# Two-layer adaLN transformer with attention, Fourier mixing, dense and routed feed-forward

A Trainium2 kernel in Tile, and a series of changes to it. Each change is traced through the code, then its result is given.

The opening block loads the tokens and the first conditioning weights, transposes the tokens into `xT`, and spreads the reciprocal norms over all partitions in the PSUM tile `psb`. For each of eight chunks, `limbs` splits the weights into two parts on the scalar and vector engines, `on_pe` multiplies them by the conditioning vector, `columns` writes `mod[0]` and `A1`, and `normed` writes the scaled and shifted activations. `prods` feeds those activations, chunk by chunk, into four projection accumulators whose weights come from `Stream`. Later blocks run the mixers, the dense feed-forward and the routed experts from the same kind of streamed weight parts. Tile pools with a fixed number of slots per tag hold every buffer; the dependencies recorded in code order, and the release of a slot after its tile's last access, order the engines.

## The inputs

The reference program's inputs, by name, type and shape:

~~~text
x: float32 [1, 256, 1024]
c: float32 [1, 1024]
ctx: float32 [1, 256, 1024]
c_ctx: float32 [1024]
w_mod: float32 [2, 1024, 6144]
b_mod: float32 [2, 6144]
norm1_g: float32 [2, 1024]
norm2_g: float32 [2, 1024]
w_in: float32 [2, 1024, 3328]
sink: float32 [2, 8]
w_fourier: float32 [2, 512, 1024]
w_attn: float32 [2, 512, 1024]
w_out: float32 [2, 1024, 1024]
w_gate_d: float32 [1, 1024, 2816]
w_up_d: float32 [1, 1024, 2816]
w_down_d: float32 [1, 2816, 1024]
w_router: float32 [1, 1024, 8]
w_gate_e: float32 [1, 8, 1024, 3584]
w_up_e: float32 [1, 8, 1024, 3584]
w_down_e: float32 [1, 8, 3584, 1024]
final_g: float32 [1024]
~~~

## The kernel

This version passes the check below. Parts that the changes do not touch are left out, as marked.

~~~python
import itertools
from contextlib import ExitStack
import numpy as np
import concourse.bass as bass
import concourse.tile as tile
from concourse import mybir
from concourse._compat import with_exitstack
from concourse.masks import make_identity
F32 = mybir.dt.float32
F32R = mybir.dt.float32r
I32 = mybir.dt.int32
AF = mybir.ActivationFunctionType
OP = mybir.AluOpType
AX = mybir.AxisListType
PSUM = bass.MemoryType.PSUM
D = 1024
KC = D // 128
TL = 256
TC = 256
T2 = TL + TC
GRID_W = 64
NG = 4
NH = 8
NKV = 2
HD = 64
OFF_Q = 512
OFF_K = 1024
OFF_V = 1152
OFF_G = 1280
IN_W = 3328
FF_D = 2816
NE = 8
FF_E = 3584
NMOD = 6
EPS = 1e-6
NEG = -1e30
ROPE_BASE = 10000.0
# ... lines 38 to 55 left out
N_SPLIT = 2
PACE = ({"attn": 0.75, "mod": 0.3}, {"attn": 0.5})
LAG = (9, 20)
N_HLB = 5
NT_ = 3
NTAB = 2 * 256 + 256 + 1024
def ap_of(t, off, pat):
    return bass.AP(tensor=t.tensor, offset=t.offset + off, ap=pat)
@with_exitstack
def hybrid_kernel(ctx, tc, x, c, ctx_in, c_ctx, w_mod, b_mod, norm1_g, norm2_g, w_in, sink, w_fourier,
# ... lines 66 to 68 left out
    V, A, P_, G, S = nc.vector, nc.scalar, nc.tensor, nc.gpsimd, nc.sync
    dbg = dbg or {}
    def dump(name, ap):
        if name in dbg:
            S.dma_start(dbg[name], ap)
    const = ctx.enter_context(tc.tile_pool(name="const", bufs=1))
    rawp = ctx.enter_context(tc.tile_pool(name="raw", bufs=2))
# ... lines 76 to 82 left out
    def step(q):
        while bgq[q]:
            try:
                next(bgq[q][0])
                return True
            except StopIteration:
                bgq[q].pop(0)
        return False
    def tick(n=1):
        for _ in range(n):
            ticks[0] += 1
            for q in ("attn", "mod"):
                credit[q] += pace[q]
                if credit[q] >= 1.0:
                    credit[q] -= 1.0
                    step(q)
    def drain(q):
        while step(q):
            ticks[0] += 1
    def need(l, unit):
        while done.get((l, unit)) is None and step("mod"):
            pass
    class Stream:
# ... lines 106 to 118 left out
        def load(self):
            if self.loaded == len(self.units):
                return
            n, parts = self.units[self.loaded]
            pool, tag = next(self.slots)
            t = pool.tile([128, 8, 256], F32, name="raw", tag=tag)
            k0 = 0
            for ap, nk in parts:
                S.dma_start(t[:, k0:k0 + nk, :], ap)
                k0 += nk
            self.raw[self.loaded] = t
            self.loaded += 1
        def split(self):
# ... lines 132 to 137 left out
            h = self.hlp.tile([128, 8, 128], F32R, name="wh", tag="wh")
            lo = self.hlp.tile([128, 8, 128], F32R, name="wl", tag="wl")
# ... lines 140 to 152 left out
        def ahead(self):
            self.low()
            while self.split_n < min(self.next + self.look, len(self.halves)):
                self.split()
        def take(self):
            while self.split_n <= self.next:
                self.split()
            if self.split_n == self.next + 1:
                self.low()
            r = self.limb.pop(self.next)
            self.next += 1
            return r
    def wcols(w, off_rows, n, c0, width):
        return ap_of(w, off_rows * width + c0, [[width, 128], [128 * width, n], [1, 256]])
    def mm3(stream, ps, wh, wl, ks, acts, start=True, stop=True):
        n = len(ks)
        for i, k in enumerate(ks):
# ... lines 170 to 175 left out
    cvec = const.tile([128, KC, 2], F32, name="cvec")
    cld = const.tile([128, 2, KC], F32, name="cld")
    S.dma_start(cld[:, 0, :], ap_of(c, 0, [[KC, 128], [1, KC]]))
    S.dma_start(cld[:, 1, :], ap_of(c_ctx, 0, [[KC, 128], [1, KC]]))
    ident = const.tile([128, 128], F32, name="ident")
    make_identity(nc, ident)
    ones = const.tile([128, 128], F32, name="ones")
    G.memset(ones, 1.0)
    one_col = const.tile([128, 15], F32, name="one_col")
    G.memset(one_col, 0.0)
    G.memset(one_col[:, 7:8], 1.0)
    mhalf = const.tile([128, 4], F32, name="mhalf")
    G.memset(mhalf, -0.5)
    A.activation(cvec.rearrange("p k v -> p v k"), cld, AF.Silu)
    xT = const.tile([128, KC, T2], F32, name="xT")
    mod = [const.tile([128, 48, 2], F32, name=f"mod{l}") for l in range(2)]
    cols = const.tile([128, 128], F32, name="cols")
    A1 = const.tile([128, KC, 2], F32, name="A1")
    A2 = const.tile([128, KC, 2], F32, name="A2")
    ga = const.tile([128, KC, 2], F32, name="ga")
    sink_b = const.tile([128, 16], F32, name="sink_b")
    v4 = const.tile([128, 4], F32, name="v4")
    rstd = const.tile([128, 4], F32, name="rstd")
    ss4 = const.tile([128, 4], F32, name="ss4")
    ssq = const.tile([128, 2, 2], F32, name="ssq")
# ... lines 201 to 203 left out
    def adaln_units(ps_pool, todo, raw_at, nraw, acc_at, nacc, queue, rows=None, may=None):
        total, first, nv0 = sum(t[2] for t in todo), todo[0], todo[0][2]
        gathered = [0, None]
        def finish(l, u, nv, acc):
            if rows:
                while may and not may():
                    yield
                if gathered[1] is None:
                    gathered[1] = ps_pool.tile([8, 512], F32, name="psr", tag="s", bufs=2)
# ... lines 213 to 218 left out
                if gathered[0] == total:
# ... lines 220 to 223 left out
                    pt = ps_pool.tile([128, 4, nu, nv], F32, name="psm", tag="t", bufs=NT_)
# ... lines 225 to 236 left out
            ps = ps_pool.tile([128, 4, 2], F32, name="psm", tag="t", bufs=NT_)
# ... lines 238 to 245 left out
            yield
        def load(i):
            l, u, nv = todo[i // 8]
            r = raw_at(i)
            queue.dma_start(r, ap_of(w_mod, l * D * NMOD * D + (i % 8) * NMOD * D + u * 512,
                                 [[KC * NMOD * D, 128], [1, 512]]))
            return r
# ... lines 253 to 282 left out
    def scale_cols(dst, l, chunk, gcol, nv):
        V.scalar_tensor_tensor(dst[:, :, :nv], mod[l][:, chunk * 8:chunk * 8 + 8, :nv], 1.0,
                               gcol[:, :, None].to_broadcast([128, 8, nv]), op0=OP.add, op1=OP.mult)
    def gate_cols(l, chunk, factor, nv):
        V.tensor_scalar(ga[:, :, :nv], mod[l][:, chunk * 8:chunk * 8 + 8, :nv], factor, None, op0=OP.mult)
    def make_rstd(src, t0, nt):
        sl = slice(t0, t0 + nt)
        V.tensor_scalar(v4[:, sl], src, 1.0 / D, EPS, op0=OP.mult, op1=OP.add)
        G.tensor_tensor(rstd[:, sl], v4[:, sl], mhalf[:, sl], op=OP.pow)
    def sum_squares(ch, ssum, q, lo, hi):
        if ch == 0:
            A.activation(ssum[:, lo:hi], xT[:, ch, lo:hi], AF.Square)
            return
        A.activation(q, xT[:, ch, lo:hi], AF.Square)
        V.tensor_tensor(ssum[:, lo:hi], ssum[:, lo:hi], q, op=OP.add)
    def stats(ssum, v, ps_pool):
        ps = ps_pool.tile([128, 2], F32, name="pst", tag="t", bufs=NT_)
        for t in range(2):
            c0 = (2 * v + t) * 128
            P_.matmul(ps[:, t:t + 1], ssum[:, c0:c0 + 128], ones[:, 0:1], start=True, stop=True)
        make_rstd(ps, 2 * v, 2)
    class Norm:
        def __init__(self, scale, shift, ring, dg, ps_pool, limbs=None, keep=None, tb=NT_):
            self.scale, self.shift, self.ring, self.dg = scale, shift, ring, dg
            self.limbs, self.keep, self.t, self.n = limbs, keep, {}, 0
            self.psb = ps_pool.tile([128, 512], F32, name="psb", tag="t", bufs=tb)
        def begin(self, v):
            dg = self.dg[:, 2 * v:2 * v + 2, :]
            V.tensor_tensor(dg, ident[:, None, :].to_broadcast([128, 2, 128]),
                            rstd[:, 2 * v:2 * v + 2, None].to_broadcast([128, 2, 128]), op=OP.mult)
            P_.matmul(self.psb[:, v * 256:(v + 1) * 256], ones, dg.rearrange("p t i -> p (t i)"),
                      start=True, stop=True)
            self.a(0, v)
            self.a(1, v)
# ... lines 317 to 341 left out
    def two(n, nk, acts):
        w = [stream.take(), stream.take()]
        ps = [psA.tile([128, 512], F32, name="psp", tag="mm", bufs=3) for _ in range(2)]
# ... lines 345 to 355 left out
    def tail(nk, acts, done_with, hooks):
        w = [stream.take() for _ in range(3)]
        ps = [psA.tile([128, 512], F32, name="psp", tag="mm", bufs=3) for _ in range(3)]
# ... lines 359 to 373 left out
    def pair(stream, psA, hh, hl, norm=None, hooks={}):
        w = [stream.take(), stream.take()]
        ps = [psA.tile([128, 512], F32, name="psp", tag="mm", bufs=3) for _ in range(2)]
# ... lines 377 to 392 left out
    def attention(l, nt, sb, ps_pool, QS, QS_at, KK, VV, o_out, prog):
        items = [(j, t, a) for j in range(NH // 2) for t in range(nt) for a in range(2)]
        Pt, PT, o32, rest = {}, {}, {}, []
        def keys(t):
            return (0, 512) if t < 2 else (256, 512)
        def ready(i):
            return i >= len(items) or QS_at.get(2 * items[i][0] + items[i][2], 1 << 30) <= ticks[0]
        def scores(i):
# ... lines 401 to 407 left out
            ps = ps_pool.tile([128, 512], F32, name="pss", tag="s", bufs=2)
# ... lines 409 to 414 left out
            st = sb.tile([128, 8], F32, name="st", tag="st", bufs=6)
# ... lines 416 to 420 left out
        def exps(i):
            if i >= len(items):
                return
            ps, st, n, snk = Pt[i]
            p = sb.tile([128, 512], F32, name="p", tag="p", bufs=4)
            A.activation(p[:, :n], ps[:, :n], AF.Exp, bias=st[:, 1:2], accum_out=st[:, 2:3])
            A.activation(st[:, 3:4], snk, AF.Exp, bias=st[:, 1:2])
            Pt[i] = p, st, n
        def divide(i):
            if not 0 <= i < len(items):
                return
            p, st, n = Pt[i]
            V.tensor_tensor(st[:, 4:5], st[:, 2:3], st[:, 3:4], op=OP.add)
            V.reciprocal(st[:, 5:6], st[:, 4:5])
            V.tensor_scalar(p[:, :n], p[:, :n], st[:, 5:6], None, op0=OP.mult)
        def flip(i):
# ... lines 437 to 439 left out
            if a == 0:
                PT[j, t] = [sb.tile([128, 4, 2, 128], F32R, name=nm, tag="pT", bufs=4) for nm in ("pTh", "pTl")]
            hi, lo = PT[j, t]
            pt = ps_pool.tile([128, 4, 128], F32, name="ptr", tag="t", bufs=NT_)
# ... lines 444 to 449 left out
        def values(j, t):
# ... lines 451 to 453 left out
            po = ps_pool.tile([128, 256], F32, name="po", tag="t", bufs=NT_)
# ... lines 455 to 458 left out
            if t == 0:
                o32[j] = sb.tile([128, nt * 128], F32, name="o32", tag="o32", bufs=1)
            half = sb.tile([64, 256], F32, name="half", tag="rr", bufs=2)
# ... lines 462 to 497 left out
    def fourier_first(streams, sb, ps_pool, u, nab):
        r = []
        for s in range(streams):
            ps = ps_pool.tile([128, 2, 256], F32, name="psab", tag="mm", bufs=3)
# ... lines 502 to 504 left out
            ab = sb.tile([128, 2, 256], F32, name="ab", tag="ab", bufs=nab)
# ... lines 506 to 509 left out
    def fourier_second(abs_, g, ps_pool, f_out):
        for s, ab in enumerate(abs_):
            ps = ps_pool.tile([128, 512], F32, name="psf", tag="mm", bufs=3)[:, :256]
# ... lines 513 to 521 left out
        def win(c0):
            return (8, [(ap_of(w_in, base + c0, [[IN_W, 128], [128 * IN_W, 8], [1, 256]]), 8)])
        def sq(w, rows, c0):
            return ap_of(w, l * rows * D + c0, [[D, 128], [128 * D, rows // 128], [1, 256]])
# ... lines 526 to 534 left out
    PARTS = ((0, 8), (8, 16), (16, 22))
    def dense_units():
        us = []
        for a, b in PARTS:
            for j in range(a, b, 2):
                for w in (w_gate_d, w_up_d):
                    us.append((8, [(ap_of(w, j * 128, [[FF_D, 128], [128 * FF_D, 8], [1, 256]]), 8)]))
            for f2 in range(4):
                us.append((b - a, [(ap_of(w_down_d, a * 128 * D + f2 * 256,
                                          [[D, 128], [128 * D, b - a], [1, 256]]), b - a)]))
        return us
    tabp = A_st.enter_context(tc.tile_pool(name="tabp", bufs=1))
    four_c = tabp.tile([128, 256], F32, name="four_c")
    masks = tabp.tile([128, 2, 128], F32R, name="masks")
    ident_r = tabp.tile([128, 128], F32R, name="ident_r")
    tab = []
    def load_tab():
        tab.clear()
        for i, o_ in enumerate((0, 768, 1280)):
            tab.append(tabp.tile([128, 512], F32, name=f"tab{i}", tag="tab", bufs=3))
            S.dma_start(tab[i], ap_of(tabs, o_, [[NTAB, 128], [1, 512]]))
    rope = lambda i: tab[0][:, i * 256:(i + 1) * 256]
    four_t = lambda a, k: tab[1 + a][:, k * 256:(k + 1) * 256]
    hlp = A_st.enter_context(tc.tile_pool(name="hl", bufs=4))
    rA = A_st.enter_context(tc.tile_pool(name="rA", bufs=2))
    hh0 = rA.tile([128, KC, T2], F32R, name="hh", tag="r16")
    hl0 = rA.tile([128, KC, T2], F32R, name="hl", tag="r16")
    psA = A_st.enter_context(tc.tile_pool(name="psA", bufs=2, space=PSUM))
    with ExitStack() as st:
        ld = st.enter_context(tc.tile_pool(name="ld", bufs=1))
        rows = ld.tile([128, 128], F32, name="rows")
        mraw, part, hx, xin, early, early_w = {}, {}, {}, {}, [], []
        big = lambda nm: ld.tile([128, 2048], F32, name=nm, tag="big", bufs=4)
        def mload(c):
            mraw[c] = big("mraw").rearrange("p (k n) -> p k n", k=8)
            for i in range(2):
                S.dma_start(mraw[c][:, :, i * 128:(i + 1) * 128],
                            ap_of(w_mod, i * D + c * 128, [[KC * NMOD * D, 128], [NMOD * D, 8], [1, 128]]))
        def xload(s):
            src = (x, ctx_in)[s]
            xin[s] = big("xin").rearrange("p (t n) -> p t n", t=2)
            S.dma_start(xin[s], ap_of(src, 0, [[D, 128], [128 * D, 2], [1, D]]))
        tx = ld.tile([128, KC, T2], F32, name="tx")
        c4 = ld.tile([128, KC, 4], F32R, name="c4")
        A.activation(c4[:, :, 0:2], cvec, AF.Copy)
        V.tensor_tensor(c4[:, :, 2:4], cvec, c4[:, :, 0:2].bitcast(F32), op=OP.subtract)
        both = ld.tile([4, 2], F32, name="both")
        V.tensor_tensor(both, ident[0:4, 0:2], ident[0:4, 2:4], op=OP.add)
        def limbs(c, eng):
            part[c] = []
            for i in range(2):
                h = ld.tile([128, 4, 256], F32R, name="mh", tag="mh", bufs=4)
                lo = ld.tile([128, 4, 256], F32R, name="ml", tag="ml", bufs=4)
                src = mraw[c][:, 4 * i:4 * i + 4, :]
                A.activation(h, src, AF.Copy)
                eng.tensor_tensor(lo, src, h.bitcast(F32), op=OP.subtract)
                part[c].append((h, lo))
        def on_pe(c):
            ps = hx["g", c] = psA.tile([4, 256], F32, name="psg", tag="t", bufs=NT_)
            for kc in range(8):
                for z, w in enumerate(part[c][kc // 4]):
                    P_.matmul(ps, c4[:, kc, :], w[:, kc % 4, :], start=(kc == 0 and z == 0), stop=(kc == 7 and z == 1))
        def columns(c):
            rw = ld.tile([4, 256], F32, name="rw", tag="rw", bufs=2)
            A.activation(rw, hx.pop(("g", c)), AF.Copy)
            pc = psA.tile([128, 2, 2], F32, name="psm", tag="t", bufs=NT_)
            for i in range(2):
                P_.matmul(pc[:, i, :], rw[:, i * 128:(i + 1) * 128], both, start=True, stop=True)
            to_mod(c, pc)
        def on_dve(c, k0=0, k1=8):
            if k0 == 0:
                part[c] = [ld.tile([128, 256], F32, name="acc", tag=f"acc{v}", bufs=1) for v in range(2)]
            for kc in range(k0, k1):
                for v in range(2):
                    sc, acc = cvec[:, kc, v:v + 1], part[c][v]
                    if kc == 0:
                        V.tensor_scalar(acc, mraw[c][:, kc, :], sc, None, op0=OP.mult)
                    else:
                        V.scalar_tensor_tensor(acc, mraw[c][:, kc, :], sc, acc, op0=OP.mult, op1=OP.add)
        def dve_cols(c):
            pc = psA.tile([128, 2, 2], F32, name="psm", tag="t", bufs=NT_)
            for i in range(2):
                for v in range(2):
                    P_.matmul(pc[:, i, v:v + 1], part[c][v][:, i * 128:(i + 1) * 128], ones[:, 0:1],
                              start=True, stop=True)
            to_mod(c, pc)
        def to_mod(c, pc):
            for i in range(2):
                j = i * 8 + c
                V.tensor_tensor(mod[0][:, j, :], pc[:, i, :], bcol(0)[:, j:j + 1].to_broadcast([128, 2]), op=OP.add)
            V.scalar_tensor_tensor(A1[:, c, :], mod[0][:, 8 + c, :], 1.0, g1col(0)[:, c:c + 1].to_broadcast([128, 2]),
                                   op0=OP.add, op1=OP.mult)
        def x_in(s):
            for t in range(2):
                junk = tx[:, 2 * t:2 * t + 2, :].rearrange("p a b -> p (a b)")
                A.activation(junk, xin[s][:, t, :], AF.Square, accum_out=ss4[:, 2 * s + t:2 * s + t + 1])
                for q in range(2):
                    pt = psA.tile([128, 4, 128], F32, name="pt", tag="s", bufs=2)
                    for k in range(4):
                        P_.transpose(pt[:, k, :], xin[s][:, t, (4 * q + k) * 128:(4 * q + k + 1) * 128], ident)
                    t0 = s * 256 + t * 128
                    dst = xT[:, 4 * q:4 * q + 4, t0:t0 + 128]
                    if q == 0 or s == 0:
                        V.tensor_copy(dst, pt)
                    else:
                        A.activation(dst, pt, AF.Copy)
            make_rstd(ss4[:, 2 * s:2 * s + 2], 2 * s, 2)
        def over_tokens(v):
            if v == 0:
                hx["psb"] = psA.tile([128, 512], F32, name="psb", tag="mm", bufs=3)
            dg = ld.tile([128, 2, 128], F32, name="dg", tag="dg", bufs=2)
            V.tensor_tensor(dg, ident[:, None, :].to_broadcast([128, 2, 128]),
                            rstd[:, 2 * v:2 * v + 2, None].to_broadcast([128, 2, 128]), op=OP.mult)
            P_.matmul(hx["psb"][:, v * 256:(v + 1) * 256], ones, dg.rearrange("p t i -> p (t i)"),
                      start=True, stop=True)
        def scaled_x(c0, c1, eng):
            for c in range(c0, c1):
                if eng is G and "sbb" not in hx:
                    hx["sbb"] = ld.tile([128, 512], F32, name="sbb", tag="sbb", bufs=1)
                    A.activation(hx["sbb"], hx["psb"], AF.Copy)
                eng.tensor_tensor(tx[:, c, :], xT[:, c, :], hx.get("sbb", hx["psb"]), op=OP.mult)
        def normed(c, eng):
            t2 = ld.tile([128, 512], F32, name="t2", tag="t2", bufs=2)
            for v in range(2):
                vs = slice(v * 256, (v + 1) * 256)
                eng.tensor_scalar(t2[:, vs], tx[:, c, vs], A1[:, c, v:v + 1], mod[0][:, c, v:v + 1],
                                  op0=OP.mult, op1=OP.add)
                A.activation(hh0[:, c, vs], tx[:, c, vs], AF.Identity, bias=mod[0][:, c, v:v + 1],
                             scale=A1[:, c, v:v + 1])
            V.tensor_tensor(hl0[:, c, :], t2, hh0[:, c, :].bitcast(F32), op=OP.subtract)
        def take():
            early_w.append(stream.take())
            early.append(psA.tile([128, 512], F32, name="psp", tag="mm", bufs=3) if len(early) < 3 else
                         psA.tile([128, 512], F32, name="psq", tag="s", bufs=2))
        def prods(tiles, chunks):
            for i in tiles:
                wh, wl = early_w[i]
                for k in chunks:
                    P_.matmul(early[i], wh[:, k, :], hh0[:, k, :], start=(k == 0), stop=False)
                    P_.matmul(early[i], wl[:, k, :], hh0[:, k, :], start=False, stop=False)
                    P_.matmul(early[i], wh[:, k, :], hl0[:, k, :], start=False, stop=(k == KC - 1))
        def small():
            S.dma_start(rows[0:96, :], ap_of(b_mod, 0, [[128, 96], [1, 128]]))
            S.dma_start(rows[96:112, :], ap_of(norm1_g, 0, [[128, 16], [1, 128]]))
            S.dma_start(rows[112:128, :], ap_of(norm2_g, 0, [[128, 16], [1, 128]]))
        def gain_cols():
            pr = psA.tile([128, 128], F32, name="pr", tag="t", bufs=NT_)
            P_.transpose(pr, rows, ident)
            V.tensor_copy(cols, pr)
        def make_masks():
            V.tensor_copy(ident_r, ident)
            mk = ld.tile([128, 2, 128], F32, name="mk")
            G.memset(mk, 0.0)
            G.affine_select(out=mk[:, 0, :], in_=mk[:, 0, :], pattern=[[-1, 128]], base=0,
                            channel_multiplier=1, compare_op=OP.is_ge, fill=NEG)
            G.affine_select(out=mk[:, 1, :], in_=mk[:, 1, :], pattern=[[1, 128]], base=0,
                            channel_multiplier=-1, compare_op=OP.is_ge, fill=NEG)
            V.tensor_copy(masks, mk)
        stream = Stream(mixer_units(0) + dense_units() + mixer_units(1), hlp, 3, 0)
        xload(0)
        small()
        xload(1)
        mload(0)
        mload(1)
        stream.load()
        x_in(0)
        gain_cols()
        over_tokens(0)
        x_in(1)
        mload(2)
        mload(3)
        over_tokens(1)
        limbs(0, V)
        scaled_x(0, 1, V)
        on_pe(0)
        limbs(1, V)
        columns(0)
        scaled_x(1, 8, G)
        take()
        take()
        normed(0, V)
        for c in range(1, KC + 2):
            if c == 2:
                stream.load()
            if c + 3 < KC:
                mload(c + 3)
            if c == 4:
                load_tab()
                S.dma_start(four_c, ap_of(tabs, 512, [[NTAB, 128], [1, 256]]))
                S.dma_start(sink_b, ap_of(sink, 0, [[0, 128], [1, 16]]))
            if c + 1 < KC:
                limbs(c + 1, V)
            if c < KC:
                on_pe(c)
            if c > 1 and c - 2 < KC:
                prods((0, 1), (c - 2,))
            if c == 4:
                take()
                take()
                prods((2, 3), (0, 1))
            if c < KC:
                columns(c)
                normed(c, V)
            if c >= 4 and c - 2 < KC:
                prods((2, 3), (c - 2,))
        make_masks()
    dump("xT", xT)
    def mixer(l, limbs, r16, psk, psv, when_mixed=None, when_merging=None, pre=()):
        n = T2 if l == 0 else TL
        hh, hl = limbs
        attn_st = ExitStack()
        def proj(nn):
            wh, wl = stream.take()
            ps = psA.tile([128, 512], F32, name="psp", tag="mm", bufs=3)
            mm3(stream, ps[:, :nn], wh, wl, range(8), [(hh[:, k, :nn], hl[:, k, :nn]) for k in range(8)])
            return ps
        pre = list(pre)
        lp = mixer_st[l].enter_context(tc.tile_pool(name=f"lp{l}", bufs=1))
        at = attn_st.enter_context(tc.tile_pool(name=f"attn{l}", bufs=1))
        KK = [[at.tile([128, T2], F32R, name=f"kk{kv}{i}") for i in range(2)] for kv in range(NKV)]
        VV = at.tile([128, 4, NKV, 128], F32R, name="VV")
        QS = {}
        def rotate(dst, ps, nn, scale):
            raw = at.tile([128, 256], F32, name="rraw", tag="rr", bufs=2)
            sh = at.tile([128, 256], F32, name="rsh", tag="rr", bufs=2)
            A.activation(raw, ps[:, :256], AF.Copy, scale=scale)
            if nn > 256:
                A.activation(dst[:, 256:nn], ps[:, 256:nn], AF.Copy, scale=scale)
            V.stream_shuffle(sh, raw, [(j + 16) % 32 for j in range(32)])
            V.tensor_tensor(raw, raw, rope(0), op=OP.mult)
            V.tensor_tensor(sh, sh, rope(1), op=OP.mult)
            V.tensor_tensor(dst[:, :256], raw, sh, op=OP.add)
        def q_tile(j):
            ps = pre.pop(0) if pre else proj(n)
            q = lp.tile([128, 512], F32, name="q", tag=f"q{j % 2}", bufs=1)
            rotate(q, ps, n, 0.125)
            pending.append(lambda: q_limbs(j, q))
        def q_limbs(j, q):
            for a in range(2):
                QS_at[2 * j + a] = ticks[0] + LAG[l]
                s_ = QS[2 * j + a] = at.tile([128, n], F32R, name="qs", tag="qs", bufs=4)
                me, ot = slice(a * 64, a * 64 + 64), slice(64 - a * 64, 128 - a * 64)
                A.activation(s_[me, :], q[me, :n], AF.Copy)
                V.tensor_tensor(s_[ot, :], q[me, :n], s_[me, :].bitcast(F32), op=OP.subtract)
        def settle():
            while pending:
                pending.pop(0)()
        QS_at, pending = {}, []
        kt = lp.tile([128, T2], F32, name="kt", tag="q0", bufs=1)
        rotate(kt, psk, T2, 1.0)
        vt = lp.tile([128, T2], F32, name="vt", tag="q1", bufs=1)
        A.activation(vt, psv, AF.Copy)
        for kv in range(NKV):
            hi, lo = KK[kv]
            src = slice(kv * 64, kv * 64 + 64)
            for d in (src, slice(64 - kv * 64, 128 - kv * 64)):
# ... lines 791 to 794 left out
        pv = psA.tile([128, 4, NKV, 64], F32, name="pv", tag="t", bufs=NT_)
# ... lines 796 to 800 left out
        ft = r16.tile([128, 2, 4, n], F32R, name="ft", tag="ro")
        o = r16.tile([128, 2, 4, n], F32R, name="o", tag="ro")
# ... lines 803 to 805 left out
        U, AB = {}, {}
        def u_tile(g):
            ps = proj(n)
            U[g] = lp.tile([128, 512], F32, name="U", tag="U", bufs=2)
            A.activation(U[g][:, :n], ps[:, :n], AF.Copy)
            settle()
        def first(g):
            AB[g] = fourier_first(n // 256, lp, psA, U.pop(g), 2)
        def second(g):
            fourier_second(AB.pop(g), g, psA, ft)
        def late_q(j):
            while prog["scores"] < 2 * (j - 1) * (n // 128):
                ticks[0] += 1
                step("attn")
            q_tile(j)
# ... lines 821 to 833 left out
        def gate(pool, tag, bufs, width=512):
            ps = proj(n)
            t = pool.tile([128, width], F32, name="th", tag=tag, bufs=bufs)
            A.activation(t[:, :n], ps[:, :n], AF.Tanh, scale=0.5)
            return t
        def halves(src):
            for k in range(2):
                wh, wl = stream.take()
                for i in range(2):
                    ps = psA.tile([128, 512], F32, name="psp", tag="mm", bufs=3)
                    mm3(stream, ps[:, :n], wh, wl, range(i * 4, i * 4 + 4),
                        [(src[:, 0, c_, :n], src[:, 1, c_, :n]) for c_ in range(4)])
                    yield 2 * i + k, ps
        yf = {}
        for p in range(2):
            for i, ps in halves(ft):
# ... lines 850 to 852 left out
                yf[f] = pool.tile([128, 512], F32, name="yf", tag=tag, bufs=bufs)
# ... lines 854 to 869 left out
        mg = mixer_st[l].enter_context(tc.tile_pool(name=f"mg{l}", bufs=1))
# ... lines 871 to 873 left out
        yh = mg.tile([128, KC, n], F32R, name="yh")
        yl = mg.tile([128, KC, n], F32R, name="yl")
        for p in range(2):
            th = [gate(mg, "th", 4, n) for _ in range(4)]
            for i, ps in halves(o):
                f = 4 * p + i
                y = mg.tile([128, n], F32, name="y1", tag="y1", bufs=1)
# ... lines 881 to 888 left out
    def residual(f, ps, v):
        sl = slice(v * 256, (v + 1) * 256)
        V.scalar_tensor_tensor(xT[:, f, sl], ps[:, sl], ga[:, f, v:v + 1], xT[:, f, sl], op0=OP.mult, op1=OP.add)
    def products(n, nk, acts, ssum, q, first_f, last_f, square=True, after=None):
        def done_with(f, ps):
            for v in range(n // 256):
                residual(f, ps, v)
            if square:
                sum_squares(f, ssum, q(n), 0, n)
            if after:
                after(f)
# ... lines 900 to 904 left out
        for f in range(f, last_f):
            wh, wl = stream.take()
            ps = psA.tile([128, 512], F32, name="psp", tag="mm", bufs=3)
# ... lines 908 to 911 left out
        def done_with(f, ps, v):
            residual(f, ps, v)
            sum_squares(f, ssum, q(256), v * 256, v * 256 + 256)
# ... lines 915 to 920 left out
    with ExitStack() as st:
        r16 = st.enter_context(tc.tile_pool(name="r16", bufs=2))
        modp = st.enter_context(tc.tile_pool(name="modp", bufs=1, side="right"))
        mx_ = [modp.tile([128, 512], F32, name=f"mx{i}") for i in range(4)]
        bgq["mod"].append(adaln_units(psA, [(0, u, 2) for u in (4, 5)], lambda i: mx_[2 + i % 2], 2,
                                      lambda i: mx_[:2], 1, G))
        def more_mod():
            ring = r16.tile([128, 8, T2], F32, name="ring", tag="ro")
            bgq["mod"].append(adaln_units(psA, [(0, u, 2) for u in range(6, 10)], lambda i: ring[:, i % 8, :], 8,
                                          lambda i: (mx_[:2], mx_[2:])[i % 2], 2, S,
                                          lambda: rw_of[0].tile([8, 512], F32, name="rw", tag="rw"),
                                          lambda: rw_of))
# ... lines 933 to 935 left out
        ssum = mg.tile([128, T2], F32, name="ssum", tag="y1", bufs=1)
        sq = lambda n: mg.tile([128, n], F32, name="sq", tag="th", bufs=4)
# ... lines 938 to 941 left out
        hh = rA.tile([128, KC, T2], F32R, name="hh2", tag="r16")
        hl = rA.tile([128, KC, T2], F32R, name="hl2", tag="r16")
        wide = lambda pool, tag, bufs: pool.tile([128, 2, 256], F32, name="nt", tag=tag, bufs=bufs)
        ring = [wide(lp, tag, 2) for tag in ("U", "U", "ab", "ab")]
        dg = lp.tile([128, 4, 128], F32, name="dg", tag="q0", bufs=1)
# ... lines 947 to 950 left out
        modp2 = st.enter_context(tc.tile_pool(name="modp2", bufs=1, side="right"))
        pace["mod"] = 0.5
        for todo in ([(0, u, 2) for u in range(10, 12)], [(1, u, 2) for u in range(4)],
                     [(1, u, 1) for u in range(4, 12)]):
            bgq["mod"].append(adaln_units(
                psA, todo, lambda i: modp2.tile([128, 512], F32, name="rawm", tag="rawm", bufs=8), 8,
                lambda i: [modp2.tile([128, 512], F32, name="acc", tag="acc", bufs=4) for _ in range(2)], 2, S,
                lambda: modp2.tile([8, 512], F32, name="rw", tag="rw")))
        ff = st.enter_context(tc.tile_pool(name="ff", bufs=1))
        ssum = ff.tile([128, 512], F32, name="ssum", tag="ssum")
        sq = lambda n: ff.tile([128, n], F32, name="sq", tag="sq", bufs=2)
        for a, b in PARTS:
            ah = r16.tile([128, 8, T2], F32R, name="ah", tag="ro")
            al = r16.tile([128, 8, T2], F32R, name="al", tag="ro")
            for j in range(a, b, 2):
                sg = []
                for br in range(2):
                    for k in range(2):
                        if j == 0 and br == 0:
                            ps = first[k]
                        else:
                            wh, wl = stream.take()
                            ps = psA.tile([128, 512], F32, name="psp", tag="mm", bufs=3)
                            mm3(stream, ps, wh, wl, range(8), [(hh[:, i, :], hl[:, i, :]) for i in range(8)])
                        if br == 0:
                            t = ff.tile([128, 512], F32, name="sg", tag="sg", bufs=3)
                            A.activation(t, ps, AF.Silu)
                            sg.append(t)
                        else:
                            i = j - a + k
                            t = ff.tile([128, 512], F32, name="af", tag="af", bufs=2)
# ... lines 982 to 992 left out
        hh = rA.tile([128, KC, T2], F32R, name="hh", tag="r16")
        hl = rA.tile([128, KC, T2], F32R, name="hl", tag="r16")
        ring = [wide(ff, "sg", 3) for _ in range(3)] + [wide(ff, "af", 2)]
        dg = ff.tile([128, 4, 128], F32, name="dg", tag="af", bufs=2)
        psk, psv = tail_and_pair(b - a, a_at, ssum, sq, A1, mod[1][:, 0:8, :], ring, dg, hh, hl)
        dump("x2", xT)
    rawx = ctx.enter_context(tc.tile_pool(name="rawx", bufs=2, side="right"))
# ... lines 1000 to 1002 left out
    def load_unit(pool_tag, ap):
        t = pool_tag[0].tile([128, 2048], F32, name="raw", tag=pool_tag[1])
        S.dma_start(t.rearrange("p (k n) -> p k n", k=ap.shape[1]), ap)
        return t
    wr = const.tile([128, KC, NE], F32, name="wr")
    S.dma_start(wr, ap_of(w_router, 0, [[NE, 128], [128 * NE, KC], [1, NE]]))
    slot = rawx.tile([128, 2, 128], F32, name="slot", bufs=1)
    G.iota(slot.rearrange("p a b -> p (a b)"), pattern=[[1, 256]], base=0, channel_multiplier=0,
           allow_small_or_imprecise_dtypes=True)
    before = rawx.tile([128, NE, NE], F32, name="before", bufs=1)
    G.affine_select(out=before, in_=ones[:, 0:64].rearrange("p (a b) -> p a b", a=NE),
                    pattern=[[1, NE], [-1, NE]], base=0, channel_multiplier=0, compare_op=OP.is_gt, fill=0.0)
    rt1 = lambda shape, nm: rawx.tile(shape, F32, name=nm, bufs=1)
# ... lines 1016 to 1018 left out
    d0 = rawx.tile([128, 2, 128], F32R, name="d0", bufs=1)
    xl = xT[:, :, 256:512].rearrange("p c (t i) -> p c t i", t=2)
    upto = rawx.tile([128, 128], F32, name="upto", bufs=1)
    G.affine_select(out=upto, in_=ones, pattern=[[1, 128]], base=0, channel_multiplier=-1,
                    compare_op=OP.is_gt, fill=0.0)
    def one_hot(d, e, base):
        for t in range(2):
            V.tensor_scalar(d[:, t, :], slot[:, base // 128, :], pos[:, t, e:e + 1], sel[:, t, e:e + 1],
                            op0=OP.is_equal, op1=OP.mult)
    with ExitStack() as st:
        r16 = st.enter_context(tc.tile_pool(name="r8", bufs=2))
        srow, hrow = [], []
        def rows_of_norm(mg):
# ... lines 1032 to 1037 left out
            both = r16.tile([128, 4, 4, 128], F32, name="both", tag="ro")
            srow.extend(both[:, i] for i in (0, 1))
            hrow.extend(both[:, i] for i in (2, 3))
            pb = psA.tile([128, NE], F32, name="pb", tag="t", bufs=NT_)
# ... lines 1042 to 1044 left out
            for rows, col in ((srow, A2[:, :, 0:1]), (hrow, mod[1][:, 24:32, 0:1])):
                for q in range(2):
                    dg = mg.tile([128, 4, 128], F32, name="dg", tag="dg")
# ... lines 1048 to 1051 left out
                    p = psA.tile([128, 4, 128], F32, name="prow", tag="t", bufs=NT_)
# ... lines 1053 to 1059 left out
        mp = ctx.enter_context(tc.tile_pool(name="mp", bufs=1, side="right"))
        raw2 = ctx.enter_context(tc.tile_pool(name="raw2", bufs=1, side="right"))
        first_raw = [load_unit((raw2, "raw2"), ap_of(w_gate_e, 0, [[FF_E, 128], [128 * FF_E, 4], [1, 512]]))]
        th = mp.tile([128, 2, D], F32R, name="th")
        tl = mp.tile([128, 2, D], F32R, name="tl")
        pos, sel, comb, rank = (mp.tile([128, 2, NE], F32, name=nm) for nm in ("pos", "sel", "comb", "rank"))
        most = mp.tile([128, 1], I32, name="most")
        cnt = mp.tile([128, 1], F32, name="cnt")
        gate_cols(1, 2, 0.5, 1)
        xa = [[lp.tile([128, 4, 128], F32, name="xa", tag="U" if q else "ab", bufs=2) for q in range(2)]
              for t in range(2)]
        pl = [psA.tile([128, NE], F32, name="pl", tag="s", bufs=2) for _ in range(2)]
        px = {}
        def logits(f):
            for t in range(2):
                P_.matmul(pl[t], xT[:, f, t * 128:(t + 1) * 128], w_scaled[:, f, :],
                          start=(f == 0), stop=(f == KC - 1))
        def by_tokens(f):
            for t in range(2):
                if f % 4 == 0:
                    px[t] = psA.tile([128, 4, 128], F32, name="px", tag="t", bufs=NT_)
                P_.transpose(px[t][:, f % 4, :], xT[:, f, t * 128:(t + 1) * 128], ident)
        def scaled(q, t):
            V.tensor_tensor(xa[t][q], px[t], srow[q], op=OP.mult)
            A.activation(xl[:, 4 * q:4 * q + 4, t, :], px[t], AF.Copy)
        def after(f):
            if f >= 2:
                logits(f - 2)
                by_tokens(f - 2)
                if f == 5:
                    scaled(0, 0)
                    scaled(0, 1)
        ssum = mg.tile([128, TL], F32, name="ssum", tag="y1", bufs=1)
        products(TL, 8, lambda k: (yh[:, k, :], yl[:, k, :]), ssum,
                 lambda n: mg.tile([128, n], F32, name="sq", tag="th", bufs=4), 0, 8, after=after)
# ... lines 1095 to 1111 left out
        pp = psA.tile([128, 3, NE], F32, name="pp", tag="t", bufs=NT_)
# ... lines 1113 to 1116 left out
        P_.matmul(pp[:, 2, :], ones, sel[:, 1, :], start=False, stop=True)
        def normed(t):
            for q in range(2):
                x_ = xa[t][q].rearrange("p k i -> p (k i)")
                V.scalar_tensor_tensor(x_, x_, rstd[:, t:t + 1], hrow[q].rearrange("p k i -> p (k i)"),
                                       op0=OP.mult, op1=OP.add)
                A.activation(th[:, t, q * 512:(q + 1) * 512], x_, AF.Copy)
# ... lines 1124 to 1138 left out
    with ExitStack() as st:
        raw3 = st.enter_context(tc.tile_pool(name="raw3", bufs=N_RAW3, side="right"))
        hlB = st.enter_context(tc.tile_pool(name="hlB", bufs=N_HLB))
        ex = st.enter_context(tc.tile_pool(name="ex", bufs=2))
        psB = st.enter_context(tc.tile_pool(name="psB", bufs=2, space=PSUM))
        NB = FF_E // 512
# ... lines 1145 to 1163 left out
        class Flow:
            def __init__(self, first=()):
                self.us = expert_units()
                self.raw = dict(enumerate(first))
                self.limb = {}
                self.n_load = len(first)
                self.n_split = self.next = 0
                while self.n_load < len(slots_of):
                    self.load()
            def load(self):
                i = self.n_load
                if i < len(self.us):
                    self.raw[i] = load_unit(slots_of[i % len(slots_of)], self.us[i])
                    self.n_load += 1
            def split(self):
                i = self.n_split
                if i < 2 * len(self.us):
                    r = self.raw[i // 2][:, (i % 2) * 1024:(i % 2) * 1024 + 1024]
                    h = hlB.tile([128, 1024], F32R, name="eh", tag="eh")
                    lo = hlB.tile([128, 1024], F32R, name="el", tag="el")
# ... lines 1184 to 1187 left out
                    if i % 2:
                        del self.raw[i // 2]
                        self.load()
            def take(self, look=N_HLB - 2):
                while self.n_split <= min(self.next + look, 2 * len(self.us) - 1):
                    self.split()
                r = self.limb.pop(self.next)
                self.next += 1
                return r
# ... lines 1197 to 1199 left out
        def weights():
            mx = ex.tile([128, 2], F32, name="mx", tag="mx", bufs=1)
# ... lines 1202 to 1208 left out
        def rows_of_gates():
            dg = []
            for q in range(2):
                dg.append(ex.tile([128, 4, 128], F32, name="dgx", tag="ych", bufs=2))
# ... lines 1213 to 1215 left out
            for q in range(2):
                p = psB.tile([128, 4, 128], F32, name="pgb", tag="t")
# ... lines 1218 to 1222 left out
        def gather(e, base, store):
            d = d0
            if e or base:
                d = ex.tile([128, 2, 128], F32R, name="d", tag="d")
                one_hot(d, e, base)
            yield
            xs = [ex.tile([128, KC, 128], F32R, name=nm, tag=nm) for nm in ("xh", "xlo")]
            store.update(x=xs)
            for q in range(2):
                for src, xe in zip((th, tl), xs):
                    p = psB.tile([128, 4, 128], F32, name="pg", tag="t", bufs=2)
# ... lines 1234 to 1245 left out
            p = psB.tile([128, 512], F32, name="pd", tag="t", bufs=2)
# ... lines 1247 to 1251 left out
            dT = ex.tile([128, 256], F32R, name="dT", tag="dT")
            cs = ex.tile([128, 1], F32, name="cs", tag="cs")
# ... lines 1254 to 1257 left out
        def scatter(py, info, last):
            for q in range(2):
                s4 = slice(4 * q, 4 * q + 4)
                yt = ex.tile([128, 4, 128], F32, name="yt", tag="yt", bufs=1)
                yh = ex.tile([128, 4, 128], F32R, name="ych", tag="ych", bufs=2)
                yl = ex.tile([128, 4, 128], F32R, name="ycl", tag="ycl", bufs=2)
# ... lines 1264 to 1268 left out
                for t in range(2):
                    p = psB.tile([128, 4, 128], F32, name="psc", tag="t", bufs=2)
# ... lines 1271 to 1273 left out
                    if last:
                        sq = ex.tile([128, 4, 128], F32, name="sq", tag="yt", bufs=1)
                        A.activation(sq, xl[:, s4, t, :], AF.Square, accum_out=ssq[:, q, t:t + 1])
                    yield
        def experts(base, flow):
# ... lines 1279 to 1287 left out
            for j in range(len(blocks) + 1):
                if j < len(blocks):
# ... lines 1290 to 1293 left out
                    pg = psB.tile([128, 512], F32, name="pgt", tag="g")
                    pu = psB.tile([128, 512], F32, name="pup", tag="u")
                    for br, ps in enumerate((pg, pu)):
# ... lines 1297 to 1306 left out
                        if br == 0:
                            sg = ex.tile([128, 512], F32, name="sg", tag="sg")
# ... lines 1309 to 1311 left out
                    a = ex.tile([128, 512], F32, name="a", tag="a")
# ... lines 1313 to 1316 left out
                if j > 0:
                    e, b = blocks[j - 1]
                    ah, al = aT.pop(j - 1)
                    if b == 0:
                        py = [psB.tile([128, 512], F32, name=f"py{q}", tag=f"y{q}", bufs=1) for q in range(2)]
# ... lines 1322 to 1337 left out
        def transpose_act(a, aT, j):
            p = psB.tile([128, 4, 128], F32, name="pat", tag="t", bufs=2)
            for k in range(4):
                P_.transpose(p[:, k, :], a[:, k * 128:(k + 1) * 128], ident)
            ah = ex.tile([128, 4, 128], F32R, name="eah", tag="eah")
            al = ex.tile([128, 4, 128], F32R, name="eal", tag="eal")
# ... lines 1344 to 1353 left out
        for t in range(2):
            for q in range(2):
                s4 = slice(4 * q, 4 * q + 4)
                fo = ex.tile([128, 4, 128], F32, name="fo", tag=("sg", "a")[t])
# ... lines 1358 to 1360 left out
_INS = ['x', 'c', 'ctx', 'c_ctx', 'w_mod', 'b_mod', 'norm1_g', 'norm2_g', 'w_in', 'sink', 'w_fourier',
        'w_attn', 'w_out', 'w_gate_d', 'w_up_d', 'w_down_d', 'w_router', 'w_gate_e', 'w_up_e', 'w_down_e',
        'final_g']
def kernel(**inputs):
# ... lines 1365 to 1368 left out
    for name in _INS + ["tabs"]:
        a = shape_tables() if name == "tabs" else np.ascontiguousarray(inputs[name])
        arrays[f"in_{name}"] = a
        args.append(nc.dram_tensor(f"in_{name}", a.shape, mybir.dt.from_np(a.dtype), kind="ExternalInput").ap())
    args.append(nc.dram_tensor("out_0", (1, TL, D), F32, kind="ExternalOutput").ap())
# ... lines 1374 to 1378 left out
~~~

## The check

Each version is built for the chip and then run in the instruction-level simulator with its race detector on. The run must end, and the outputs must be finite and agree with the reference within bounds. A version can fail by a data race (a PSUM bank conflict among them), a semaphore race, a deadlock, NaN or inf, wrong values, a read of memory that it has not written, or a refusal by the build. The simulator fills memory that was never written with NaN and refuses most reads of bytes that still belong to an earlier tile. Tile gives a tile its slot at its first write; tiles of one tag take their slots in the order in which the code first writes them, while other ready work may be reordered; a deadlock over slots is found when the kernel is built.

## Change 1, to the kernel above

~~~diff
--- before.py
+++ after.py
@@ -713,30 +713,45 @@
         take()
         take()
         normed(0, V)
-        for c in range(1, KC + 2):
-            if c == 2:
-                stream.load()
-            if c + 3 < KC:
-                mload(c + 3)
-            if c == 4:
-                load_tab()
-                S.dma_start(four_c, ap_of(tabs, 512, [[NTAB, 128], [1, 256]]))
-                S.dma_start(sink_b, ap_of(sink, 0, [[0, 128], [1, 16]]))
-            if c + 1 < KC:
-                limbs(c + 1, V)
-            if c < KC:
-                on_pe(c)
-            if c > 1 and c - 2 < KC:
-                prods((0, 1), (c - 2,))
-            if c == 4:
-                take()
-                take()
-                prods((2, 3), (0, 1))
-            if c < KC:
-                columns(c)
-                normed(c, V)
-            if c >= 4 and c - 2 < KC:
-                prods((2, 3), (c - 2,))
+        mload(3)
+        limbs(1, V)
+        on_pe(1)
+        prods((0, 1), (0,))
+        normed(1, G)
+        mload(4)
+        on_dve(2)
+        prods((0, 1), (1,))
+        mload(5)
+        take()
+        take()
+        dve_cols(2)
+        normed(2, G)
+        limbs(3, V)
+        on_pe(3)
+        prods((0, 1), (2,))
+        normed(3, G)
+        prods((2, 3), (0, 1, 2))
+        on_dve(4)
+        mload(6)
+        prods((0, 1, 2, 3), (3,))
+        mload(7)
+        load_tab()
+        S.dma_start(four_c, ap_of(tabs, 512, [[NTAB, 128], [1, 256]]))
+        S.dma_start(sink_b, ap_of(sink, 0, [[0, 128], [1, 16]]))
+        dve_cols(4)
+        normed(4, G)
+        limbs(5, V)
+        on_pe(5)
+        normed(5, G)
+        prods((0, 1, 2, 3), (4,))
+        limbs(6, V)
+        on_pe(6)
+        normed(6, G)
+        prods((0, 1, 2, 3), (5,))
+        limbs(7, V)
+        on_pe(7)
+        normed(7, V)
+        prods((0, 1, 2, 3), (6, 7))
         make_masks()
     dump("xT", xT)
     def mixer(l, limbs, r16, psk, psv, when_mixed=None, when_merging=None, pre=()):
~~~

The change replaces the loop over conditioning chunks by a written-out sequence that mixes on_pe, on_dve and dve_cols, moves most normed calls to G and reorders the loads and prods. Two things are to be checked: whether every column of mod[0] and A1 is written before the normed call that reads it, and whether the repeated mload(3) and limbs(1, V) find slots in big, mh and ml.

In this block `to_mod(c, pc)` writes `mod[0]` columns c and 8 + c and `A1[:, c, :]`, and it is called from `columns` and `dve_cols`. `on_pe(c)` stops earlier: it leaves its sums in the PSUM tile kept as `hx["g", c]`. `columns(0)` still stands before `normed(0, V)`, so column 0 is written. After `mload(3)` the new sequence continues with `limbs(1, V)`, `on_pe(1)`, `prods((0, 1), (0,))` and `normed(1, G)`, and calls no `columns(1)`; only chunks 2 and 4 get a `dve_cols`. `normed(1, G)` takes `bias=mod[0][:, c, v:v + 1]` with c = 1, a column that nothing ahead of it has written. The `A1` operand of the same instruction lacks the same `to_mod`.

The repeated `mload(3)` is the seventh `big` tile on four slots, and `mraw[0]` is free once `limbs(0, V)` has read it. The second `limbs(1, V)` asks for the fifth and sixth `mh` and `ml` tiles, and `on_pe(0)`, written above it, ends the reads of the first two. The slots suffice; the unwritten column of `mod[0]` is what the version reads.

Verdict: it reads memory that it has not written, or goes out of bounds.

Result: the version read memory that it had not written, or went out of bounds.

~~~text
RuntimeError: Attempt to read data for sbuf tensor mod0_81 (id: 13) accessed memory that's uninitialized
~~~

## Change 2, to the kernel above

~~~diff
--- before.py
+++ after.py
@@ -649,10 +649,13 @@
                       start=True, stop=True)
         def scaled_x(c0, c1, eng):
             for c in range(c0, c1):
-                if eng is G and "sbb" not in hx:
-                    hx["sbb"] = ld.tile([128, 512], F32, name="sbb", tag="sbb", bufs=1)
-                    A.activation(hx["sbb"], hx["psb"], AF.Copy)
-                eng.tensor_tensor(tx[:, c, :], xT[:, c, :], hx.get("sbb", hx["psb"]), op=OP.mult)
+                if eng is G:
+                    if "sbb" not in hx:
+                        hx["sbb"] = ld.tile([128, 512], F32, name="sbb", tag="sbb", bufs=1)
+                        A.activation(hx["sbb"], hx["psb"], AF.Copy)
+                    eng.tensor_tensor(tx[:, c, :], xT[:, c, :], hx["sbb"], op=OP.mult)
+                else:
+                    eng.tensor_tensor(tx[:, c, :], xT[:, c, :], hx["psb"], op=OP.mult)
         def normed(c, eng):
             t2 = ld.tile([128, 512], F32, name="t2", tag="t2", bufs=2)
             for v in range(2):
@@ -735,8 +738,12 @@
             if c < KC:
                 columns(c)
                 normed(c, V)
+            if c > 3 and c < 7:
+                scaled_x(c, c + 1, G)
             if c >= 4 and c - 2 < KC:
                 prods((2, 3), (c - 2,))
+            if c == 6:
+                scaled_x(7, 8, V)
         make_masks()
     dump("xT", xT)
     def mixer(l, limbs, r16, psk, psv, when_mixed=None, when_merging=None, pre=()):
~~~

The change makes scaled_x choose sbb or psb by engine and adds scaled_x calls inside the loop for chunks 4 to 7, the last on V. Two things are to be checked: whether the late V read of psb can finish before the third psp tile needs its mm slot, and whether each tx chunk holds the scaled values whenever normed reads it.

Tag `mm` of `psA` has `bufs=3`. `psb` takes one slot in `over_tokens(0)`; `early[0]` and `early[1]` take the other two at c = 2 and accumulate until `stop=(k == KC - 1)`, at c = 9. The third `take()`, at c = 4, also names `mm`, and `prods((2, 3), (0, 1))` writes that tile first. Only `psb` could make room, and its last reader is now `scaled_x(7, 8, V)` at c = 6.

In code order that multiplication stands on V behind `to_mod(4, pc)`, which reads the matmuls of `columns(4)`, and on PE those stand behind `prods((2, 3), (0, 1))`. The Trainium skill, "PSUM — Partial Sum Buffer", states that V's queue is strict FIFO and that matmuls start in program order. In that order the third `psp` waits for `psb`, `psb` for V, V for `columns(4)`, and `columns(4)` for the third `psp`.

The `tx` chunks are in order: `scaled_x(1, 8, G)` fills chunks 1 to 7 beforehand, and the later calls store the same products again. The slot circle alone stops the build.

Verdict: it deadlocks.

Result: the version deadlocked.

~~~text
DeadlockException: Deadlock detected!
Tile psp_461 (needed by I-469, InstMatmult from kernel.py::676) is waiting for a slot of tag 'mm' of pool 'psA' (bufs=3); all of that tag's slots are held by psb_165, psp_261, psp_268.
Tile raw_794 (needed by I-795, InstDMACopy from kernel.py::127) is waiting for a slot of tag 'raw' (without tag= or offset=, a tile's tag is its name) of pool 'raw' (bufs=2); all of that tag's slots are held by raw_317, raw_466.
If the tiles on a line above must be live at the same time, raise bufs= for their tag or give some of them another tag.
  line 1381, in kernel: with tile.TileContext(nc) as tc:
~~~

## Change 3, to the kernel above

~~~diff
--- before.py
+++ after.py
@@ -583,8 +583,8 @@
         def limbs(c, eng):
             part[c] = []
             for i in range(2):
-                h = ld.tile([128, 4, 256], F32R, name="mh", tag="mh", bufs=4)
-                lo = ld.tile([128, 4, 256], F32R, name="ml", tag="ml", bufs=4)
+                h = ld.tile([128, 4, 256], F32R, name="mh", tag="mh", bufs=3)
+                lo = ld.tile([128, 4, 256], F32R, name="ml", tag="ml", bufs=3)
                 src = mraw[c][:, 4 * i:4 * i + 4, :]
                 A.activation(h, src, AF.Copy)
                 eng.tensor_tensor(lo, src, h.bitcast(F32), op=OP.subtract)
~~~

The change lowers the slots of the mh and ml tags in limbs from four to three each. Two things are to be checked: whether on_pe(c) can release a slot without waiting on the limbs(c + 1) call written before it, and whether the pairs kept in part[c] still own their bytes when the matmuls of on_pe(c) read them.

In the loop `limbs(c + 1, V)` is written before `on_pe(c)` and needs two slots per tag. By then `on_pe(c - 1)` has ended the reads of `part[c - 1]`, so `part[c]` holds two slots and one is free. The first pair takes it; the second pair needs the slot of `part[c][0]`, which the matmuls of `on_pe(c)` for kc 0 to 3 give up. Those read `c4` and `part[c]`, filled by an earlier `limbs` call, and write `psg` of tag `t`. The nearest earlier users of `t`, `psg` and `pc` of chunk c - 1, end with `columns(c - 1)`, written above. Nothing that `on_pe(c)` or the matmuls written above it need comes from `limbs(c + 1, V)`, so no circle forms.

Each tag sees sixteen tiles, two per chunk, on three slots, and their reads end in the order in which the tiles are first written, so each tile follows the one three places before it. `part[c + 1][1]` follows `part[c][0]`, last read at kc = 3; `part[c + 2][0]` follows `part[c][1]`, last read at kc = 7. A slot passes on only after all accessors of its tile, so `on_pe(c)` reads both pairs while they own their bytes.

Verdict: it passes the check.

Result: the version passed the check.

## Change 4, to the kernel above

This one passes the check and is taken as given; some later changes start from it.

~~~diff
--- before.py
+++ after.py
@@ -649,10 +649,13 @@
                       start=True, stop=True)
         def scaled_x(c0, c1, eng):
             for c in range(c0, c1):
-                if eng is G and "sbb" not in hx:
-                    hx["sbb"] = ld.tile([128, 512], F32, name="sbb", tag="sbb", bufs=1)
-                    A.activation(hx["sbb"], hx["psb"], AF.Copy)
-                eng.tensor_tensor(tx[:, c, :], xT[:, c, :], hx.get("sbb", hx["psb"]), op=OP.mult)
+                if eng is G:
+                    if "sbb" not in hx:
+                        hx["sbb"] = ld.tile([128, 512], F32, name="sbb", tag="sbb", bufs=1)
+                        A.activation(hx["sbb"], hx["psb"], AF.Copy)
+                    eng.tensor_tensor(tx[:, c, :], xT[:, c, :], hx["sbb"], op=OP.mult)
+                else:
+                    eng.tensor_tensor(tx[:, c, :], xT[:, c, :], hx["psb"], op=OP.mult)
         def normed(c, eng):
             t2 = ld.tile([128, 512], F32, name="t2", tag="t2", bufs=2)
             for v in range(2):
~~~

## Change 5, on top of change 4

~~~diff
--- before.py
+++ after.py
@@ -583,8 +583,8 @@
         def limbs(c, eng):
             part[c] = []
             for i in range(2):
-                h = ld.tile([128, 4, 256], F32R, name="mh", tag="mh", bufs=4)
-                lo = ld.tile([128, 4, 256], F32R, name="ml", tag="ml", bufs=4)
+                h = ld.tile([128, 4, 256], F32R, name="mh", tag="mh", bufs=3)
+                lo = ld.tile([128, 4, 256], F32R, name="ml", tag="ml", bufs=3)
                 src = mraw[c][:, 4 * i:4 * i + 4, :]
                 A.activation(h, src, AF.Copy)
                 eng.tensor_tensor(lo, src, h.bitcast(F32), op=OP.subtract)
@@ -712,7 +712,7 @@
         on_pe(0)
         limbs(1, V)
         columns(0)
-        scaled_x(1, 8, G)
+        scaled_x(1, 4, G)
         take()
         take()
         normed(0, V)
@@ -738,8 +738,12 @@
             if c < KC:
                 columns(c)
                 normed(c, V)
+            if c > 3 and c < 7:
+                scaled_x(c, c + 1, G)
             if c >= 4 and c - 2 < KC:
                 prods((2, 3), (c - 2,))
+            if c == 6:
+                scaled_x(7, 8, V)
         make_masks()
     dump("xT", xT)
     def mixer(l, limbs, r16, psk, psv, when_mixed=None, when_merging=None, pre=()):
~~~

The change gives mh and ml three slots each, shortens the early scaled_x call to chunks 1 to 3, and moves chunks 4 to 7 into the loop, the last on V. Two things are to be checked: whether psb can be released in time for the third psp tile of tag mm, and whether each tx chunk is written before the normed call that reads it.

`scaled_x(7, 8, V)` at c = 6 takes the `else` branch and reads `hx["psb"]`, so `psb` keeps its `mm` slot until then. The tag has `bufs=3`: `psb` holds one, and `early[0]` and `early[1]` hold two from c = 2 at least until their chunk 7 at c = 9. At c = 4 the first matmul of `prods((2, 3), (0, 1))` needs a slot for the third `psp`.

PE has the `columns(4)` matmuls behind that one; V has `to_mod(4, pc)`, which reads them, ahead of `scaled_x(7, 8, V)`. By the Trainium skill, "PSUM — Partial Sum Buffer", matmuls start in program order and V is strict FIFO. In the code's order the third `psp` needs the slot of `psb`, `psb` needs V's last read, V needs `columns(4)`, and `columns(4)` needs the third `psp` to go first.

The `tx` order is a second fault. `x_in` and the early calls write chunks 0 to 3 only, and `normed(4, V)` precedes `scaled_x(4, 5, G)`, so chunk 4 is read unwritten. The deadlock is met first, because slots are settled when the kernel is built.

Verdict: it deadlocks.

Result: the version deadlocked.

~~~text
DeadlockException: Deadlock detected!
Tile psp_457 (needed by I-465, InstMatmult from kernel.py::676) is waiting for a slot of tag 'mm' of pool 'psA' (bufs=3); all of that tag's slots are held by psb_165, psp_257, psp_264.
Tile raw_790 (needed by I-791, InstDMACopy from kernel.py::127) is waiting for a slot of tag 'raw' (without tag= or offset=, a tile's tag is its name) of pool 'raw' (bufs=2); all of that tag's slots are held by raw_313, raw_462.
If the tiles on a line above must be live at the same time, raise bufs= for their tag or give some of them another tag.
  line 1381, in kernel: with tile.TileContext(nc) as tc:
~~~

## Change 6, on top of change 4

~~~diff
--- before.py
+++ after.py
@@ -583,14 +583,14 @@
         def limbs(c, eng):
             part[c] = []
             for i in range(2):
-                h = ld.tile([128, 4, 256], F32R, name="mh", tag="mh", bufs=4)
-                lo = ld.tile([128, 4, 256], F32R, name="ml", tag="ml", bufs=4)
+                h = ld.tile([128, 4, 256], F32R, name="mh", tag="mh", bufs=3)
+                lo = ld.tile([128, 4, 256], F32R, name="ml", tag="ml", bufs=3)
                 src = mraw[c][:, 4 * i:4 * i + 4, :]
                 A.activation(h, src, AF.Copy)
                 eng.tensor_tensor(lo, src, h.bitcast(F32), op=OP.subtract)
                 part[c].append((h, lo))
         def on_pe(c):
-            ps = hx["g", c] = psA.tile([4, 256], F32, name="psg", tag="t", bufs=NT_)
+            ps = psA.tile([4, 256], F32, name="psg", tag="t", bufs=NT_)
             for kc in range(8):
                 for z, w in enumerate(part[c][kc // 4]):
                     P_.matmul(ps, c4[:, kc, :], w[:, kc % 4, :], start=(kc == 0 and z == 0), stop=(kc == 7 and z == 1))
@@ -698,48 +698,61 @@
         small()
         xload(1)
         mload(0)
-        mload(1)
         stream.load()
         x_in(0)
         gain_cols()
         over_tokens(0)
         x_in(1)
-        mload(2)
-        mload(3)
+        mload(1)
         over_tokens(1)
         limbs(0, V)
-        scaled_x(0, 1, V)
+        scaled_x(0, 2, V)
+        mload(2)
         on_pe(0)
-        limbs(1, V)
-        columns(0)
-        scaled_x(1, 8, G)
+        stream.load()
+        scaled_x(2, 8, G)
         take()
         take()
         normed(0, V)
-        for c in range(1, KC + 2):
-            if c == 2:
-                stream.load()
-            if c + 3 < KC:
-                mload(c + 3)
-            if c == 4:
-                load_tab()
-                S.dma_start(four_c, ap_of(tabs, 512, [[NTAB, 128], [1, 256]]))
-                S.dma_start(sink_b, ap_of(sink, 0, [[0, 128], [1, 16]]))
-            if c + 1 < KC:
-                limbs(c + 1, V)
-            if c < KC:
-                on_pe(c)
-            if c > 1 and c - 2 < KC:
-                prods((0, 1), (c - 2,))
-            if c == 4:
-                take()
-                take()
-                prods((2, 3), (0, 1))
-            if c < KC:
-                columns(c)
-                normed(c, V)
-            if c >= 4 and c - 2 < KC:
-                prods((2, 3), (c - 2,))
+        mload(3)
+        limbs(1, V)
+        on_pe(1)
+        prods((0, 1), (0,))
+        normed(1, G)
+        mload(4)
+        on_dve(2)
+        prods((0, 1), (1,))
+        mload(5)
+        take()
+        take()
+        dve_cols(2)
+        normed(2, G)
+        limbs(3, V)
+        on_pe(3)
+        prods((0, 1), (2,))
+        normed(3, G)
+        prods((2, 3), (0, 1, 2))
+        on_dve(4)
+        mload(6)
+        prods((0, 1, 2, 3), (3,))
+        mload(7)
+        load_tab()
+        S.dma_start(four_c, ap_of(tabs, 512, [[NTAB, 128], [1, 256]]))
+        S.dma_start(sink_b, ap_of(sink, 0, [[0, 128], [1, 16]]))
+        dve_cols(4)
+        normed(4, G)
+        limbs(5, V)
+        on_pe(5)
+        normed(5, G)
+        prods((0, 1, 2, 3), (4,))
+        limbs(6, V)
+        on_pe(6)
+        normed(6, G)
+        prods((0, 1, 2, 3), (5,))
+        limbs(7, V)
+        on_pe(7)
+        normed(7, V)
+        prods((0, 1, 2, 3), (6, 7))
         make_masks()
     dump("xT", xT)
     def mixer(l, limbs, r16, psk, psv, when_mixed=None, when_merging=None, pre=()):
~~~

The change gives mh and ml three slots, stops on_pe from storing its PSUM tile in hx, and replaces the chunk loop by a written-out sequence mixing on_pe and on_dve. Two things are to be checked: whether each limbs call gets its mh and ml slots from finished on_pe reads, and whether every mod[0] and A1 column is written before normed reads it.

Each `limbs` call in the new sequence is followed by its own `on_pe` before the next `limbs` call. `limbs(0, V)` takes two of three `mh` slots, and `limbs(1, V)` takes the third and then the slot of `part[0][0]`, whose reads end with the kc = 3 matmuls of `on_pe(0)`, written above. The later calls, for chunks 3, 5, 6 and 7, also stand after the `on_pe` whose slots they reuse, and `ml` goes the same way. The slots suffice.

`to_mod` writes `mod[0]` columns c and 8 + c and `A1[:, c, :]`; its callers in this block are `columns` and `dve_cols`. `on_pe(c)` now puts its sums in a local `ps` that it neither stores nor copies, and the sequence calls `columns` for no chunk. `dve_cols(2)` and `dve_cols(4)` remain, both after `normed(0, V)`. That first call already names `mod[0][:, c, v:v + 1]` with c = 0, as a scalar on V and as the bias on A. Nothing has written that column, nor `A1[:, 0, :]` beside it, so the version reads unwritten bytes of `mod[0]`.

Verdict: it reads memory that it has not written, or goes out of bounds.

Result: the version read memory that it had not written, or went out of bounds.

~~~text
RuntimeError: Attempt to read data for sbuf tensor mod0_81 (id: 13) accessed memory that's uninitialized
~~~

## Change 7, to the kernel above

~~~diff
--- before.py
+++ after.py
@@ -709,7 +709,7 @@
         on_pe(0)
         limbs(1, V)
         columns(0)
-        scaled_x(1, 8, G)
+        scaled_x(1, 4, G)
         take()
         take()
         normed(0, V)
@@ -735,8 +735,12 @@
             if c < KC:
                 columns(c)
                 normed(c, V)
+            if c > 3 and c < 7:
+                scaled_x(c, c + 1, G)
             if c >= 4 and c - 2 < KC:
                 prods((2, 3), (c - 2,))
+            if c == 6:
+                scaled_x(7, 8, V)
         make_masks()
     dump("xT", xT)
     def mixer(l, limbs, r16, psk, psv, when_mixed=None, when_merging=None, pre=()):
~~~

The change shortens the early scaled_x call on G to chunks 1 to 3 and issues chunks 4 to 7 inside the loop, the last on V. Two things are to be checked: whether each tx chunk is written before the normed call that reads it, and whether the V call for chunk 7 reads a scale tile, sbb or psb, that still owns its bytes.

`x_in` uses `tx[:, 2 * t:2 * t + 2, :]` with t = 0 and 1 as scratch, which touches chunks 0 to 3. `scaled_x(0, 1, V)` and the shortened `scaled_x(1, 4, G)` write the same four chunks. The first write of chunk 4 is therefore `scaled_x(4, 5, G)`, inside the loop at c = 4. In that iteration `normed(c, V)` is written above it and reads `tx[:, c, vs]` on V and on A. Dependencies follow the code's order, so the G write is held behind those reads, and `normed(4, V)` reads chunk 4 before anything has stored to it. Chunks 5 and 6 have the same inverted order, one and two iterations later; chunk 7 is written at c = 6 and read at c = 7.

The V call evaluates `hx.get("sbb", hx["psb"])` after `scaled_x(1, 4, G)` has put `"sbb"` in `hx`, so it reads `sbb`; looking up `hx["psb"]` issues nothing. `sbb` is the one tile of its tag and keeps its slot, and `psb` frees its `mm` slot early. The unwritten chunk of `tx` decides.

Verdict: it reads memory that it has not written, or goes out of bounds.

Result: the version read memory that it had not written, or went out of bounds.

~~~text
RuntimeError: Attempt to read data for sbuf tensor tx_113 (id: 30) accessed memory that's uninitialized
~~~
